# A change to a kernel

A Trainium2 kernel in raw Bass. Each change is traced through the code before it is run; then its result is given, and at the end why.

## The inputs

From the reference program:

~~~python
D_MODEL = 1024
BATCH = 1
SEQ = 256
DEPTH = 2
N_HEADS = 16
HEAD_DIM = D_MODEL // N_HEADS
ATTN_W = N_HEADS * HEAD_DIM
DIL_PAIRS = ((128, 1), (512, 4), (2048, 16))
N_DIL = len(DIL_PAIRS)
BLOCK = 128
KV_RANK = 256
N_IDX_HEADS = 8
IDX_DIM = 64
TOPK_MAX = 256
N_MEM = 256
N_CROSS_HEADS = 4
CROSS_HEAD_DIM = 64
CROSS_WIDTH = N_CROSS_HEADS * CROSS_HEAD_DIM
REL_BUCKETS = 32
REL_MAX_DIST = 2048
D_FF_DENSE = 2816
N_EXPERTS = 8
TOP_K_EXPERTS = 2
D_FF_EXPERT = 3584
RMS_EPS = 1e-6
NEG_INF = -1e30
A_IN = N_DIL * ATTN_W + 2 * ATTN_W + CROSS_WIDTH
B_IN = ATTN_W + KV_RANK + N_IDX_HEADS * IDX_DIM + IDX_DIM + N_IDX_HEADS + CROSS_WIDTH
OUT_IN = ATTN_W + CROSS_WIDTH
N_EVEN = (DEPTH + 1) // 2
N_ODD = DEPTH // 2
kernel_name = "hybrid_dilated_dsa_moe_decoder"
_drawn_inputs = setup_inputs
def setup_inputs(seed: int = 0) -> dict:
    key = jax.random.key(seed)
    ks = iter(jax.random.split(key, 32))
    nrm = lambda shape, fan_in: jax.random.normal(next(ks), shape, jnp.float32) * (fan_in ** -0.5)
    gain = lambda shape: 1.0 + 0.02 * jax.random.normal(next(ks), shape, jnp.float32)
    D = D_MODEL
    return {
        "x": jax.random.normal(next(ks), (BATCH, SEQ, D), jnp.float32),
        "mem": jax.random.normal(next(ks), (BATCH, N_MEM, D), jnp.float32),
        "rel_bias": 0.2 * jax.random.normal(next(ks), (REL_BUCKETS, N_HEADS), jnp.float32),
        "mem_norm": gain((D,)),
        "final_norm": gain((D,)),
        "mixer_norm": gain((DEPTH, D)),
        "ffn_norm": gain((DEPTH, D)),
        "w_mem_kv": nrm((DEPTH, D, 2 * CROSS_WIDTH), D),
        "w_out": nrm((DEPTH, OUT_IN, D), OUT_IN),
        "even_w_in": nrm((N_EVEN, D, A_IN), D),
        "even_w_gate": nrm((N_EVEN, D, D_FF_DENSE), D),
        "even_w_up": nrm((N_EVEN, D, D_FF_DENSE), D),
        "even_w_down": nrm((N_EVEN, D_FF_DENSE, D), D_FF_DENSE),
        "odd_w_in": nrm((N_ODD, D, B_IN), D),
        "odd_kv_norm": gain((N_ODD, KV_RANK)),
        "odd_w_uk": nrm((N_ODD, KV_RANK, N_HEADS, HEAD_DIM), KV_RANK),
        "odd_w_uv": nrm((N_ODD, KV_RANK, N_HEADS, HEAD_DIM), KV_RANK),
        "odd_w_router": nrm((N_ODD, D, N_EXPERTS), D),
        "odd_w_gate": nrm((N_ODD, N_EXPERTS, D, D_FF_EXPERT), D),
        "odd_w_up": nrm((N_ODD, N_EXPERTS, D, D_FF_EXPERT), D),
        "odd_w_down": nrm((N_ODD, N_EXPERTS, D_FF_EXPERT, D), D_FF_EXPERT),
    }
def setup_inputs(seed=0):
    import zlib
    import numpy as np
    out = dict(_drawn_inputs(seed))
    spreads = {}
    factors = {'mem_norm': 4.842, 'final_norm': 2.879, 'odd_kv_norm': 3.261}
    for name, (base, spread) in spreads.items():
        noise = np.random.default_rng([zlib.crc32(name.encode()), seed]).standard_normal(out[name].shape)
        drawn = base * np.exp(spread * noise) if base else spread * noise
        out[name] = __import__('jax').numpy.asarray(drawn.astype(out[name].dtype))
    for name, factor in factors.items():
        out[name] = (out[name] * factor).astype(out[name].dtype)
    return out
~~~

## The kernel

This version passes the check below. Parts that the changes do not touch are left out, as marked.

~~~python
import math
from contextlib import ExitStack
import numpy as np
import concourse.bass as bass
from concourse import mybir
F32 = mybir.dt.float32
F32R = mybir.dt.float32r
I32 = mybir.dt.int32
U32 = mybir.dt.uint32
ALU = mybir.AluOpType
ACT = mybir.ActivationFunctionType
P = 128
D = 1024
DC = D // P
SEQ = 256
TT = SEQ // P
HEADS, HD = 16, 64
PAIRS = HEADS // 2
XPAIRS = 2
NPAIR = PAIRS + XPAIRS
# ... lines 21 to 24 left out
NBR = 3
DIL = ((128, 1), (512, 4), (2048, 16))
BUCKETS, MAX_DIST = 32, 2048
# ... lines 28 to 46 left out
LATE = PAIRS - 1
# ... lines 48 to 54 left out
def distance_buckets(n):
    half = BUCKETS // 2
# ... lines 57 to 109 left out
        last, loaded = [None] * SLOTS, [0] * SLOTS
        def add(key, slot, loads=1):
            self.at[key] = len(self.slot)
            loaded[slot] += loads
            self.previous.append(last[slot])
            self.loads.append(loaded[slot])
            last[slot] = len(self.slot)
            self.slot.append(slot)
# ... lines 118 to 144 left out
class Pair:
    def __init__(self, l, idx, par, span=None):
        self.l, self.idx, self.par = l, idx, par
        self.span = [idx] if span is None else list(span)
        self.g = 2 * idx + par
        gs = [2 * i + par for i in self.span]
        self.cross = gs[0] >= PAIRS
        self.nbr = 1 if self.cross or l else NBR
        self.kind = "cross" if self.cross else ("even", "odd")[l]
        self.mats = 1 if self.cross else self.nbr + 2
        self.gs = gs
# ... lines 156 to 159 left out
    def before(self):
        full = (NBR + 2, 3)[self.l]
        return self.value(lambda g: full * g if g <= PAIRS else full * PAIRS + g - PAIRS)
    def bank(self, m):
        full = (NBR + 2, 3)[self.l]
        g = self.gs[0]
        return 3 + ((full * g if g <= PAIRS else full * PAIRS + g - PAIRS) + m) % 2
def pair_at(l, g):
    return Pair(l, g // 2, g % 2)
def steps(l, engine, one):
    last = PAIRS // 2 - 3
    span = range(0, last + 1)
    with engine.Fori(0, last + 1) as i:
        for par in range(2):
            now = Pair(l, i, par, span)
            nxt = Pair(l, i + (par + 1) // 2, (par + 1) % 2, [k + (par + 1) // 2 for k in span])
            aft = Pair(l, i + 1, par, [k + 1 for k in span])
            one(now, nxt, aft)
    for g in range(2 * (last + 1), NPAIR):
        one(pair_at(l, g), *(pair_at(l, h) if h < NPAIR else None for h in (g + 1, g + 2)))
def build(nc, x, mem, rel_bias, gains, final_norm, consts, w_mem_kv, w_out, even_w_in, even_w_gate,
# ... lines 181 to 205 left out
    with ExitStack() as ctx:
        def sb(name, shape, dt=F32):
            return ctx.enter_context(nc.sbuf_tensor(name, shape, dt))
        def sem(name):
            return ctx.enter_context(nc.semaphore(name))
        ps = ctx.enter_context(nc.psum_tensor("ps", [P, 8, 512], F32))
# ... lines 212 to 219 left out
        XH = sb("XH", [P, TT, D])
        h_two = sb("h_two", [P, DC, 2, SEQ], F32R)
        h_hi, h_lo = h_two[:, :, 0, :], h_two[:, :, 1, :]
        m_hi = sb("m_hi", [P, NPAIR, SEQ], F32R)
        m_lo = sb("m_lo", [P, NPAIR, SEQ], F32R)
# ... lines 225 to 232 left out
        qT = sb("qT", [P, 2, NBR, SEQ])
        kT = sb("kT", [P, 2, SEQ])
        vT = sb("vT", [P, SEQ])
        vN = sb("vN", [P, TT, P])
        kx = sb("kx", [P, 2 * XPAIRS, SEQ])
        vx = sb("vx", [P, 2 * XPAIRS, TT, P])
# ... lines 239 to 250 left out
        nar = vT[0:8, :]
        ebuf = qT[0:HEADS, :, :, :].rearrange("h r b n -> h (r b n)")[:, 0:384]
# ... lines 253 to 265 left out
        qflat = qT[:, :, :, :].rearrange("p r b n -> p (r b n)")
        fgr = qflat[:, 0:512].rearrange("p (r n) -> p r n", r=2)
        fcp = (qflat[:, 768:1024], qflat[:, 1280:1536])
        diag, spread = qflat[:, 512:512 + SEQ], qflat[:, 1024:1024 + SEQ]
        fsg = z[:, 0:512].rearrange("p (r n) -> p r n", r=2)
        fh = pr[:, 0:512].rearrange("p (r n) -> p r n", r=2)
        f_hi, f_lo = c_hi, c_lo
        esg, eh = qT[:, :, :, :].rearrange("p r b n -> p (r b n)")[:, 0:WIDE], pr[:, 0:WIDE]
        e_all = h_two[:, :, :, :].rearrange("p c s n -> p (c s n)").rearrange("p (s r k n) -> p s r k n", s=2, r=2, k=WIDE // P)
        e_hi, e_lo = e_all[:, 0, :, :, :], e_all[:, 1, :, :, :]
# ... lines 276 to 281 stand in the diff
        SGT = kiT[:, :]
        lg, sel, gate_e, oh0, oh1 = (rt[:, i:i + 16].rearrange("p (t k) -> p t k", t=2)
                                     for i in (0, 16, 32, 48, 64))
        top8 = rt[:, 80:96].rearrange("p (t k) -> p t k", t=2)
        idxf = rt[:, 96:112].rearrange("p (t k) -> p t k", t=2)
        slot1 = rt[:, 112:128].rearrange("p (t k) -> p t k", t=2)
        assert COLS <= 12
        slotc = rt[:, 128:152].rearrange("p (t k) -> p t k", t=2)
# ... lines 290 to 299 left out
        s_con, s_rel, s_idn, s_gns, s_one = map(sem, ("consts_in", "rel_in", "ident_in", "gains_in", "one_ready"))
        s_x, s_mem = ([sem(f"{n}{t}_in") for t in range(TT)] for n in ("x", "mem"))
        s_e, s_eb, s_scrw, s_bias, s_bm = map(sem, ("rel_rows", "rel_rows_sb", "rows_out", "bias_in", "bias_masked"))
        s_ss, s_ms, s_sd, s_rstd, s_xh, s_ntr, s_nhi, s_nlo = map(
            sem, ("sum_squares", "mean_square", "root", "rstd", "normalised", "norm_turned", "norm_hi", "norm_lo"))
        s_nma = sem("mean_square_part")
        s_gs, s_us, s_gc, s_uc = map(sem, ("gate_summed", "up_summed", "gate_half_copied", "up_half_copied"))
        s_xrow, s_diag, s_rb, s_rbe, s_gr = map(
            sem, ("routed_rows", "rstd_diagonal", "rstd_spread", "rstd_spread_sb", "gate_scaled"))
        s_xr, s_row0 = map(sem, ("residual_added", "row_quarter_complete"))
        s_raw = [sem(f"raw_in{s}") for s in range(SLOTS)]
        s_hi, s_lo, s_used = map(sem, ("unit_hi", "unit_lo", "unit_used"))
        names = ("evacuated", "turned_v", "values", "scores", "scores_read", "masked", "max", "exp",
# ... lines 313 to 318 stand in the diff
            sem, ("latent_chain", "latent_turned", "latent_hi", "latent_lo", "idx_scores", "idx_relu", "idx_added",
                  "keys_chosen", "topk_chain"))
        s_cnt, s_nar, s_lg, s_ex2, s_rch, s_sl, s_rank, s_tab = map(
            sem, ("counts_read", "narrow_sb", "logits", "gate_exp", "route_chain", "chosen", "ranked", "passes_known"))
        s_ring = [sem(f"ring_in{s}") for s in range(RING)]
        s_S, s_gat, s_ghi, s_glo, s_sgt, s_sgte = map(
            sem, ("pick_ready", "gathered", "tokens_hi", "tokens_lo", "put_turned", "putT"))
        s_added, s_turn = map(sem, ("sums_settled", "pool_turn"))
        s_im, s_idx, s_saved, s_rows, s_put, s_xback, s_now = map(
            sem, ("index_summed", "index_ready", "rows_saved", "rows_fetched", "rows_added", "x_back", "row_now_set"))
        s_silu, s_h, s_ht, s_ehi, s_elo, s_y, s_cmb, s_xadd = map(
            sem, ("silu_done", "hidden", "hidden_turned", "hidden_hi", "hidden_lo", "y_out", "combined", "x_added"))
        s_fin, s_out, s_fgin = map(sem, ("final", "stored", "final_gain_in"))
        s_yt, s_qss, s_fma, s_fms, s_fsd, s_frs, s_fg = map(
            sem, ("last_y_half", "quarter_squares", "final_mean_part", "final_mean", "final_root", "final_rstd",
# ... lines 334 to 340 left out
        def views(pair, hh):
            n0 = SEQ if pair.cross else P
            w = n0 + SEQ
            o = 512 * hh if pair.nbr == 1 else 0
            zs = zq if pair.nbr == NBR and hh else z
            return (zs[:, o:o + pair.nbr * w].rearrange("p (b s) -> p b s", b=pair.nbr),
                    pr[:, o:o + pair.nbr * w].rearrange("p (b s) -> p b s", b=pair.nbr), n0)
        def score_columns(pair, hh, t, b0, b1):
            if pair.nbr == 1:
                n0 = SEQ if pair.cross else P
# ... lines 351 to 355 left out
            else:
                src = ps[:, pair.bank(pair.nbr), hh * SEQ:(hh + 1) * SEQ]
# ... lines 358 to 360 left out
        def one_bank(pair):
            return pair.kind == "even" or pair.gs[-1] >= LATE
        def turned(pair, hh):
            return ps[:, 5 if hh == 0 or one_bank(pair) else 7, :]
        def probs(pair, hh):
            if pair.kind == "even":
                return (pn[:, 0:CAUSAL], pr[:, 0:CAUSAL])[hh]
            return pr[:, 512 * hh:512 * hh + (512 if pair.cross else CAUSAL)]
        def probs_turned(pair, hh):
            second = selm[:, :] if pair.kind == "even" else zq[:, 0:512]
# ... lines 371 to 373 left out
        def mem_bank(l, values):
            return ps[:, ((3, 4), (2, 7))[l][values], :]
# ... lines 376 to 385 left out
        def outs(split_unit, now, place):
            if isinstance(now.g, int):
# ... lines 388 to 393 left out
        def _(sp):
            def load(i, first, units, src, n=UNIT):
                prev = [U.previous[u] for u in units]
                if prev[0] is not None:
                    sp.wait_ge(s_lo, along(i, first, [p + 1 for p in prev]))
                slot = U.slot[units[0]]
                dst = raw[slot][:, 0:n].rearrange("p (c n) -> p c n", c=src.shape[1])
                sp.dma_start(dst, src).then_inc(s_raw[slot], 16)
            def mat(pair, m):
                l, g = pair.l, pair.g
                if pair.cross:
                    col = (Q_X, O_X)[l] + (g - PAIRS) * P
# ... lines 406 to 412 left out
            def stream_loads(l):
                span = range(1, PAIRS // 2)
                load_pair(pair_at(l, 0))
                load_pair(pair_at(l, 1))
                with sp.Fori(1, PAIRS // 2) as i:
                    for par in range(2):
                        load_pair(Pair(l, i, par, span))
                for key in late_units(l):
                    if key[0] == "pair":
                        load_pair(pair_at(l, key[2]))
# ... lines 423 to 427 left out
            for t in range(TT):
                sp.dma_start(XH[:, t, :], mem_d[:, t, :]).then_inc(s_mem[t], 16)
# ... lines 430 to 452 left out
            for half in range(2):
                dst = raw[U.slot[u]].rearrange("p (c n) -> p c n", c=DC)[:, :, half * HD:(half + 1) * HD]
                sp.dma_start(dst, w_in[1][:, :, O_KI:O_KI + HD]).then_inc(s_raw[U.slot[u]], 16)
# ... lines 456 to 461 left out
            def half_load(i, e):
# ... lines 463 to 469 left out
                dst = ring[s].rearrange("p (c n) -> p c n", c=src.shape[1])
                sp.dma_start(dst, src).then_inc(s_ring[s], 16)
            def half_free(i, before):
                sp.wait_ge(s_lo, before + 2 * (i - RING) + 2)
            load(0, 0, [U.at[("router", 0)]], w_router, NARROW)
            sp.wait_ge(s_at[1]["scores_read"], 2 * PAIRS + 1)
# ... lines 476 to 483 left out
            sp.wait_ge(s_at[1]["mixed"], 2 * NPAIR + 1)
# ... lines 485 to 499 left out
            for t in range(TT):
                sp.wait_ge(s_fin, 2 * t + 2)
                sp.dma_start(out_d[:, t, :], XH[:, t, :]).then_inc(s_out, 16)
            sp.wait_ge(s_out, 16 * TT)
        @block.gpsimd
        def _(pool):
# ... lines 506 to 519 left out
            def mask_pair(g, par, first):
                if not first:
                    pool.wait_ge(s_at[0]["probs"], 2 * g - 2)
                for b in range(NBR):
                    m = con[:, C_MASK + b * 256:C_MASK + (b + 1) * 256].rearrange("p (o s) -> p o s", o=1)
                    nc.gpsimd.tensor_tensor(bmp[:, par, :, b, :], bias[:, bass.ds(2 * g, 2), :],
# ... lines 526 to 528 left out
            with pool.Fori(1, PAIRS // 2) as i:
                for par in range(2):
                    mask_pair(2 * i + par, par, False)
# ... lines 532 to 537 left out
            save(token_rows, XH, 2)
# ... lines 539 to 559 left out
        def _(pe):
            mm, tr = nc.tensor.matmul, nc.tensor.transpose
            def mm3(dst, a, b, start, stop, **kw):
                mm(dst, a[0], b[0], start=start, stop=False, **kw)
                mm(dst, a[0], b[1], start=False, stop=False, **kw)
                return mm(dst, a[1], b[0], start=False, stop=stop, **kw)
# ... lines 566 to 572 left out
            HS, MS, CS = (h_hi, h_lo), (m_hi, m_lo), (c_hi, c_lo)
            def tok(t):
                return slice(t * P, (t + 1) * P)
            def keep_warm(n, bank):
                two = h_two[:, 0, :, :].rearrange("p s n -> p (s n)")
                for _ in range(n):
                    mm(ps[:, bank, :], h_hi[:, 0, 0:P], two, start=True, stop=True)
            def norm_turn(k):
                for c in range(DC):
                    if DC * k + c >= 4:
                        pe.wait_ge(s_nlo, DC * k + c - 3)
                    if c % (DC // 2) == 0:
                        if k in PLAIN:
                            pe.wait_ge(s_xr, XR[k] - 1 + c // (DC // 2))
                        else:
                            pe.wait_ge(s_xh, XH_AT[k] + TT + TT * (c // (DC // 2)))
                    for t in range(TT):
                        last = tr(norm_bank(c)[:, tok(t)], (X if k in PLAIN else XH)[:, t, c * P:(c + 1) * P], ident)
                    last.then_inc(s_ntr, 1)
            def product(dst, w, src, kc, norm=None):
                for c in range(kc):
                    if norm is not None:
# ... lines 595 to 600 stand in the diff
                if not (isinstance(n, int) and n < 2):
                    pe.wait_ge(S["evacuated"], n - 1)
                if pair.l == 0 and m == 0 and norm is None:
                    pe.wait_ge(S["third_read"], PAIRS if pair.cross else pair.g)
                src, kc = (CS, RC) if pair.kind == "odd" and m > 0 else (HS, DC)
# ... lines 606 to 611 stand in the diff
                pe.wait_ge(S["evacuated"], pair.before() + pair.mats)
                for t in range(TT):
                    last = tr(value_bank(pair)[:, tok(t)], vT[:, tok(t)], ident)
                last.then_inc(S["turned_v"], 1)
            def keys(pair):
                return kx[:, pair.l * XPAIRS + pair.gs[0] - PAIRS, :] if pair.cross else kT[:, pair.par, :]
            def scores(pair):
                S = s_at[pair.l]
                pe.wait_ge(S["evacuated"], pair.before() + (1 if pair.cross else pair.nbr + 1))
                pe.wait_ge(S["scores_read"], 2 * pair.g + 1)
                k = keys(pair)
                if pair.nbr == 1:
                    turns = [[(0, 0), (1, 0)]] * 2
                else:
                    turns = [[(1, 2), (0, 0), (0, 1), (0, 2), (1, 0), (1, 1)], [(1, 0), (0, 0), (0, 1), (0, 2), (1, 1), (1, 2)]]
                for i in range(len(turns[0])):
                    for hh in range(2):
                        t, b = turns[hh][i]
                        r = slice(HD * hh, HD * hh + HD)
                        if (hh, b) == (1, 2) and t:
                            pe.wait_ge(S["third_left"], pair.g + 1)
                        last = mm(score_columns(pair, hh, t, b, b + 1)[:, 0, :], qT[r, pair.par, b, tok(t)],
                                  k[r, 0:SEQ if pair.cross or t else P], start=True, stop=True)
                        if (hh, b) == (0, 2) and t:
                            last.then_inc(S["third_left"], 1)
                        if i == len(turns[0]) - 1:
                            last.then_inc(S["scores"], 1)
            def turn_probs(pair, hh):
                S = s_at[pair.l]
                pe.wait_ge(S["probs"], 2 * pair.g + hh + 1)
                pe.wait_ge(S["probsT"], 2 * pair.g + 1 + (hh if one_bank(pair) else 0))
                if pair.kind == "even" and not hh:
                    pe.wait_ge(S["values"], pair.g + 1)
                for a, b in ([(0, 0), (1, 2), (2, 1), (3, 3)] if pair.cross else [(0, 0), (1, 1), (2, 2)]):
                    last = tr(turned(pair, hh)[:, tok(b)], probs(pair, hh)[:, tok(a)], ident)
                last.then_inc(S["probs_turned"], 1)
            def mix(pair):
                S = s_at[pair.l]
                pe.wait_ge(S["probsT"], 2 * pair.g + 3)
                pe.wait_ge(S["mix_lo"], pair.g + 1)
                if not pair.cross:
                    pe.wait_ge(S["values"], pair.g + 1)
                v = (vx[:, pair.l * XPAIRS + pair.gs[0] - PAIRS, :, :] if pair.cross else vN[:, :, :])
                for t in range(TT):
                    for hh in range(2):
                        h = slice(HD * hh, HD * hh + HD)
                        n0 = 0 if pair.cross else P * t
                        last = mm(ps[h, 6, n0:SEQ], v[:, t, h], probs_turned(pair, hh)[:, SEQ * t:SEQ * (t + 1) - n0],
                                  start=(t == 0), stop=(t == TT - 1))
                        if t == TT - 1:
                            last.then_inc(S["mixed"], 1)
            def out_unit(l, ch):
                if ch == 0:
                    pe.wait_ge(s_at[l]["evacuated"], pair_at(l, NPAIR - 1).before() + 1)
                    pe.wait_ge(s_at[l]["scores_read"], 2 * PAIRS + 1)
                    if l == 0:
                        pe.wait_ge(s_at[l]["third_read"], PAIRS)
                    else:
                        pe.wait_ge(s_at[l]["values"], PAIRS)
                pe.wait_ge(s_at[l]["mix_lo"], ch + 2)
                w = split(0, 0, [U.at[("out", l, ch)]], 1)
                for t in range(TT):
                    for hf in range(2):
                        last = mm3(out_banks(t)[:, hf, :], part(MS, A_, ch, tok(t)),
                                   part(w, A_, 0, slice(hf * 512, (hf + 1) * 512)), ch == 0, ch == NPAIR - 1,
                                   skip_group_check=True)
                        if ch == NPAIR - 1 and (t, hf) != (1, 1):
                            last.then_inc(s_row0, 1)
                last.then_inc(s_used, 1)
            def step(now, nxt, aft):
                l = now.l
                def p(*ms):
                    for m in ms:
                        if m < nxt.mats:
                            project(nxt, m)
                if isinstance(now.g, int) and now.g >= LATE:
                    ahead = {LATE: ((), (0,)), LATE + 1: ((1, 2), (3,)), LATE + 2: ((4, 5), (6,))}[now.g]
                    if not now.cross:
                        project(nxt, 0)
# ... lines 691 to 696 left out
                    if nxt is not None:
                        scores(nxt)
# ... lines 699 to 701 left out
                if not now.cross:
# ... lines 703 to 707 left out
                scores(nxt)
                p(4)
                mix(now)
            def stream(l, norm=None, behind_queries=None):
                pe.sem_inc(s_at[l]["mixed"], 1)
                pe.sem_inc(s_at[l]["probs_turned"], 1)
                first = pair_at(l, 0)
                for m in range(first.mats):
                    project(first, m, norm if m == 0 else None)
                    if m == 0 and behind_queries is not None:
# ... lines 718 to 720 left out
                scores(first)
                steps(l, pe, step)
                for ch in range(LATE, NPAIR):
                    out_unit(l, ch)
            pe.wait_ge(s_one, 2)
            for _ in range(8):
                mm(ps[:, 3, 0:SEQ], zq[:, 0:P], zq[:, 0:SEQ], start=True, stop=True)
            pe.wait_ge(s_rel, 32)
            mm(ps[0:HEADS, 2, 0:384], relb[:, :], con[0:BUCKETS, C_HOT:C_HOT + 384], start=True, stop=True).then_inc(s_e, 1)
            pe.wait_ge(s_idn, 16)
            norm_turn(NORM_MEM)
            for n in range(8):
# ... lines 733 to 736 left out
                for k in range(2):
                    c = 2 * q + k
                    if l == 0:
                        pe.wait_ge(s_nlo, DC * NORM_MEM + c + 1)
                    for j in range(XPAIRS):
                        mm3(mem_bank(l, 0)[:, j * SEQ:(j + 1) * SEQ], part(w, A_, k, tok(j)), part(MS, A_, c, A_),
                            c == 0 and j == 0, c == DC - 1, skip_group_check=True)
                    for t in range(TT):
                        last = mm3(mem_bank(l, 1)[:, t * SEQ:(t + 1) * SEQ], part(MS, A_, c, tok(t)),
                                   part(w, A_, k, slice(XPAIRS * P, 2 * XPAIRS * P)),
                                   c == 0 and t == 0, c == DC - 1, skip_group_check=True)
                last.then_inc(s_used, 1)
# ... lines 749 to 753 left out
            def ffn_unit(i, first, ns, start=False, stop=False, norm=None):
                kind, c0 = FFN[ns[0]]
                c = along(i, first, [FFN[n][1] for n in ns])
                w = split(i, first, [U.at[("ffn", n)] for n in ns], 1 if kind == "down" else DC)
                par = c0 % 2
                if kind == "down":
                    pe.wait_ge(s_fa, c + 1)
                    for t in range(TT):
                        for hf in range(2):
                            last = mm3(ps[:, 2 * t + hf, :], part((f_hi, f_lo), A_, par, tok(t)),
                                       part(w, A_, 0, slice(hf * 512, (hf + 1) * 512)), start, stop, skip_group_check=True)
                            if stop and (t, hf) != (1, 1):
                                last.then_inc(s_row0, 1)
                    last.then_inc(s_used, 1)
                    return
# ... lines 769 to 782 stand in the diff
            mm(ps[:, 0, 0:SEQ], ones, diag, start=True, stop=True).then_inc(s_rb, 1)
            for n in range(2, 8):
                ffn_unit(0, 0, [n], start=FFN[n] == ("down", 0))
            span = range(1, FFN_LOOPS)
            with pe.Fori(1, FFN_LOOPS) as i:
                for k in range(6):
                    ffn_unit(i, 1, [2 + 6 * b + k for b in span])
            for n in range(2 + 6 * FFN_LOOPS, len(FFN)):
# ... lines 791 to 793 left out
            w = split(0, 0, [U.at[("idx", IDX_KEY)]], DC)
            product(ps[:, 2, 0:SEQ], w, HS, DC, NORM_MIX1)
            def narrow(u, sb_count):
                product(ps[0:8, 7, 0:SEQ], split(0, 0, [u], DC, NARROW), HS, DC, NORM_FFN1 if sb_count == 2 else None)
# ... lines 798 to 802 left out
            for j in range(4):
                w = split(0, 0, [U.at[("idx", IDX_Q + j)]], DC)
                product(ps[:, 3 + j // 2, (j % 2) * SEQ:(j % 2 + 1) * SEQ], w, HS, DC)
            turning = narrow(U.at[("idx", IDX_W)], 1)
            next(turning)
            def latent(n):
                w = split(0, 0, [U.at[("idx", IDX_C + n)]], 4)
                for t in range(TT):
                    for c in range(4):
                        last = mm3(ps[:, 5 + t, 0:RANK], part(HS, A_, 4 * n + c, tok(t)), part(w, A_, c, A_),
                                   n == 0 and c == 0, n == 1 and c == 3, skip_group_check=True)
                last.then_inc(s_used, 1)
            for h in range(IDX_HEADS):
# ... lines 816 to 821 left out
                mm(ps[:, h % 2, 0:P], qiT[r, h // 2, 0:P], kiT[r, 0:P], start=True, stop=True)
                mm(ps[:, h % 2, P:CAUSAL], qiT[r, h // 2, P:SEQ], kiT[r, :], start=True, stop=True).then_inc(s_isc, 1)
# ... lines 824 to 842 left out
            mm(ps[:, 6, 0:8], tri, sel[:, 0, :], start=True, stop=True)
            mm(ps[:, 6, 8:16], ones, sel[:, 0, :], start=True, stop=False)
            mm(ps[:, 6, 8:16], tri, sel[:, 1, :], start=False, stop=True)
            mm(ps[:, 6, 16:24], ones, sel[:, 0, :], start=True, stop=False)
            mm(ps[:, 6, 16:24], ones, sel[:, 1, :], start=False, stop=True).then_inc(s_rank, 1)
            def gather_first():
# ... lines 849 to 851 left out
                for c in range(DC):
                    for t in range(TT):
                        last = mm(ps[:, gather_bank(c), (c % 4) * P:(c % 4 + 1) * P], XH[:, t, c * P:(c + 1) * P], Sg[:, t, :],
# ... lines 855 to 857 left out
            def gather(p):
                pe.wait_ge(s_rows, 16 * p)
                for c in range(DC):
# ... lines 861 to 863 left out
            def index(p):
                pe.wait_ge(s_S, p + 1)
                for t in range(TT):
                    last = mm(ps[:, 6, 0:2], Sg[:, t, :], known[:, t, :], start=(t == 0), stop=(t == TT - 1))
                last.then_inc(s_im, 1)
            def combine_last():
# ... lines 870 to 874 left out
                for t in range(TT):
                    for hf in range(2):
                        if t == 0:
                            pe.wait_ge((s_y, s_yt)[hf], (n_pass + 1, 1)[hf])
                        mm(ps[:, (6, 0)[t] + hf, :], SGT[:, tok(t)], ysb[:, hf * 512:(hf + 1) * 512],
                           start=True, stop=True).then_inc(s_cmb, 1)
            def expert_unit(u, p):
# ... lines 882 to 905 left out
                last.then_inc(s_used, 1)
# ... lines 907 to 917 left out
            with pe.Fori(0, n_pass) as p:
                for u in range(PASS_UNITS):
                    if u in (0, DC // 2):
                        pe.wait_ge(s_glo, 2 * p + 1 + 2 * u // DC)
# ... lines 922 to 935 left out
        def _(act):
            A = nc.scalar.activation
            def hi(i, first, units, n=UNIT):
# ... lines 939 to 941 left out
                if prev[0] is not None:
                    act.wait_ge(s_used, along(i, first, [p + 1 for p in prev]))
                nc.scalar.copy(w_hi[:, slot, 0:n], raw[slot][:, 0:n]).then_inc(s_hi, 1)
            def hi_mat(pair, m):
                if pair is not None and not pair.cross and m < pair.mats:
                    hi(pair.idx, pair.span[0], pair.unit(m), width(pair, m))
            def norm_stats(k):
                src = XH if k == NORM_MEM else X
# ... lines 950 to 974 left out
            def norm_hi(k):
                act.wait_ge(s_gns, 16)
                dst = m_hi if k == NORM_MEM else h_hi
                for c in range(DC):
                    act.wait_ge(s_ntr, DC * k + c + 1)
                    A(dst[:, c, :], norm_bank(c), ACT.Copy,
                      scale=gn[:, GCOL[k] + c:GCOL[k] + c + 1]).then_inc(s_nhi, 1)
            def evac(pair, m):
                S = s_at[pair.l]
# ... lines 984 to 989 stand in the diff
                    act.wait_ge(S["mixed"], 2 * pair.g - 1)
                if not pair.cross and m == pair.nbr + 1 and not (isinstance(pair.g, int) and pair.g < 1):
                    act.wait_ge(S["turned_v"], pair.g)
                dst = qT[:, pair.par, m, :] if m < pair.nbr else kT[:, pair.par, :] if m == pair.nbr else vT[:, :]
                nc.scalar.copy(dst, ps[:, pair.bank(m), 0:SEQ]).then_inc(S["evacuated"], 1)
            def exps(pair, hh):
                S = s_at[pair.l]
                act.wait_ge(S["max"], 2 * pair.g + hh + 1)
                if pair.kind == "even" and hh:
                    act.wait_ge(S["summed"], 2 * pair.g + 1)
                zv, pv, n0 = views(pair, hh)
                for t, (a, b) in enumerate(((0, n0), (n0, n0 + SEQ))):
                    last = A(pv[:, :, a:b], zv[:, :, a:b], ACT.Exp, bias=nmx[:, hh, t:t + 1], accum_out=den[:, hh, t:t + 1])
                last.then_inc(S["exp"], 1)
            def probsT(pair, hh):
                S = s_at[pair.l]
                act.wait_ge(S["probs_turned"], 2 * pair.g + hh + 2)
                act.wait_ge(S["mixed"], 2 * pair.g + 1)
                n = 512 if pair.cross else CAUSAL
                nc.scalar.copy(probs_turned(pair, hh)[:, 0:n], turned(pair, hh)[:, 0:n]).then_inc(S["probsT"], 1)
            def step(now, nxt, aft):
                S = s_at[now.l]
                def e(m):
                    if now.gs[-1] < LATE:
                        evac(nxt, m)
                    elif not now.cross and m < XPAIRS:
                        evac((nxt, aft)[m], 0)
                def values():
                    if not now.cross:
                        act.wait_ge(S["turned_v"], now.g + 1)
                        nc.scalar.copy(vN[:, :, :].rearrange("p t n -> p (t n)"), value_bank(now)).then_inc(S["values"], 1)
# ... lines 1021 to 1023 left out
                if now.kind == "even":
# ... lines 1025 to 1028 left out
                    values()
# ... lines 1030 to 1041 left out
                else:
                    exps(now, 1)
                    e(0)
                    values()
# ... lines 1046 to 1054 left out
                act.wait_ge(S["mixed"], 2 * now.g + 3)
                nc.scalar.copy(m_hi[:, bass.ds(now.g, 1), :].rearrange("p o n -> p (o n)"), ps[:, 6, 0:SEQ]).then_inc(S["mix_hi"], 1)
                outs(hi, now, 5)
            def stream(l, done):
                act.sem_inc(s_at[l]["probsT"], 1)
                a, b = pair_at(l, 0), pair_at(l, 1)
# ... lines 1061 to 1068 left out
            nc.scalar.copy(ebuf, ps[0:HEADS, 2, 0:384]).then_inc(s_eb, 1)
            hi(0, 0, [U.at[("mem", 0)]])
            norm_hi(NORM_MEM)
            def mem_out(l):
                act.wait_ge(s_used, U.at[("mem", 4 * l + 3)] + 1)
                two = slice(XPAIRS * l, XPAIRS * (l + 1))
                nc.scalar.copy(kx[:, two, :].rearrange("p j n -> p (j n)"), mem_bank(l, 0)).then_inc(s_me, 1)
                nc.scalar.copy(vx[:, two, :, :], mem_bank(l, 1).rearrange("p (t j n) -> p j t n", t=TT, j=XPAIRS)).then_inc(s_me, 1)
# ... lines 1077 to 1085 left out
            for m in range(3):
                hi_mat(pair_at(0, 0), m)
# ... lines 1088 to 1094 left out
            def half_copy(i, first, ns):
# ... lines 1096 to 1099 left out
                act.wait_ge(s_used, along(i, first, [U.at[("ffn", n)] + 1 for n in ns]))
                if c0:
                    act.wait_ge((s_gs, s_us)[k], along(i, first, [FFN[n][1] for n in ns]))
                nc.scalar.copy(fcp[k], ps[:, (4, 6)[k] + c0 % 2, SEQ:2 * SEQ]).then_inc((s_gc, s_uc)[k], 1)
# ... lines 1104 to 1135 left out
            def narrow_out(u, count):
                act.wait_ge(s_used, u + 1)
                nc.scalar.copy(nar, ps[0:8, 7, 0:SEQ]).then_inc(s_nar, 1)
            act.wait_ge(s_used, U.at[("idx", IDX_KEY)] + 1)
            nc.scalar.copy(kiT[:, :], ps[:, 2, 0:SEQ])
            for j in range(2):
                act.wait_ge(s_used, U.at[("idx", IDX_Q + 2 * j + 1)] + 1)
                nc.scalar.copy(qiT[:, 2 * j:2 * j + 2, :].rearrange("p a n -> p (a n)"), ps[:, 3 + j, :]).then_inc(s_qie, 1)
# ... lines 1144 to 1150 left out
            act.wait_ge(s_used, U.at[("idx", IDX_C + 1)] + 1)
# ... lines 1152 to 1163 left out
            def expert_hi(u, p):
# ... lines 1165 to 1167 left out
                act.wait_ge(s_used, PASS_UNITS * p + BASE + u - SLOTS + 1)
                nc.scalar.copy(w_hi[:, slot, :], ring[s][:, (u % 2) * UNIT:(u % 2 + 1) * UNIT]).then_inc(s_hi, 1)
# ... lines 1170 to 1173 left out
            for t in range(TT):
                A(XH[:, t, :], X[:, t, :], ACT.Copy, scale=rstd[:, t:t + 1]).then_inc(s_xrow, 1)
# ... lines 1176 to 1192 left out
            def y_out(p, n=D):
                act.wait_ge(s_used, PASS_UNITS * p + BASE)
# ... lines 1195 to 1198 left out
            def one_pass(p, last):
                for u in range(SLOTS, PASS_UNITS):
                    v = u - SLOTS
                    kind, j, q = ORDER[v]
                    if kind == "gate" and v == last_unit(kind, j):
                        act.wait_ge(s_used, PASS_UNITS * p + BASE + v + 1)
# ... lines 1205 to 1238 left out
            A(XH[:, 1, 0:512], X[:, 1, 0:512], ACT.Copy, scale=frs[:, 1:2]).then_inc(s_fin, 1)
        @block.vector
        def _(dve):
            V = nc.vector
            def rest(dst, src, lead):
                return V.tensor_tensor(dst, src, lead.bitcast(F32), ALU.subtract)
# ... lines 1245 to 1251 left out
            def lo_mat(pair, m):
                if pair is not None and not pair.cross and m < pair.mats:
                    lo(pair.idx, pair.span[0], pair.unit(m), width(pair, m))
            def rest_scaled(dst, src, gain, lead):
                return V.scalar_tensor_tensor(out=dst, in0=src, scalar=gain, in1=lead.bitcast(F32),
# ... lines 1257 to 1261 left out
            def norm_rows(k):
                src = XH if k == NORM_MEM else X
# ... lines 1264 to 1277 left out
                if k == NORM_MIX0:
                    dve.wait_ge(s_ntr, DC)
                for hf in range(2):
                    q = slice(hf * 512, (hf + 1) * 512)
                    for t in range(TT):
                        V.tensor_scalar(XH[:, t, q], src[:, t, q], rstd[:, t:t + 1], None, ALU.mult).then_inc(s_xh, 1)
            def norm_lo(k):
                hi_, lo_ = (m_hi, m_lo) if k == NORM_MEM else (h_hi, h_lo)
                for c in range(DC):
                    dve.wait_ge(s_nhi, DC * k + c + 1)
                    rest_scaled(lo_[:, c, :], norm_bank(c), gn[:, GCOL[k] + c:GCOL[k] + c + 1],
                                hi_[:, c, :]).then_inc(s_nlo, 1)
            def read_scores(pair, hh, t, b0, b1):
                zv, pv, n0 = views(pair, hh)
                dst = zv[:, b0:b1, (0, n0)[t]:(n0, n0 + SEQ)[t]]
                src = score_columns(pair, hh, t, b0, b1)
                if pair.cross:
                    return V.tensor_scalar(dst, src, SCALE, None, ALU.mult)
                cols = slice(P, SEQ) if t == 0 else slice(0, SEQ)
                add = bmp[:, pair.par, hh, b0:b1, cols] if pair.l == 0 else bias[:, bass.ds(2 * pair.g + hh, 1), cols]
                return V.scalar_tensor_tensor(out=dst, in0=src, scalar=SCALE, in1=add, op0=ALU.mult, op1=ALU.add)
            def head_scores(pair):
                S = s_at[pair.l]
                if pair.kind == "even":
                    dve.wait_ge(s_bm, NBR * pair.g + NBR)
                    dve.wait_ge(S["scores"], 2 * pair.g + 2)
                    read_scores(pair, 0, 1, 2, 3)
                    read_scores(pair, 1, 1, 2, 3).then_inc(S["third_read"], 1)
                for hh in range(2):
                    n = 2 * pair.g + hh
                    zv, pv, n0 = views(pair, hh)
                    dve.wait_ge(S["scores"], n + 1)
                    read_scores(pair, hh, 0, 0, pair.nbr)
                    read_scores(pair, hh, 1, 0, min(pair.nbr, 2)).then_inc(S["scores_read"], 1)
                    dve.wait_ge(S["scores_read"], n + 2)
                    if pair.kind == "odd":
                        V.tensor_tensor(zv[:, 0, :], zv[:, 0, :], selm[:, :], ALU.add).then_inc(S["masked"], 1)
                        dve.wait_ge(S["masked"], n + 1)
# ... lines 1316 to 1321 stand in the diff
                zv, pv, n0 = views(pair, hh)
                dve.wait_ge(S["exp"], n + 1)
                V.reciprocal(rden[:, hh, :], den[:, hh, :]).then_inc(S["dve_rden"], 1)
                src = pv[:, 0, :]
                if pair.nbr == NBR:
                    if hh:
                        dve.wait_ge(S["probs"], n)
# ... lines 1329 to 1334 left out
                if pair.kind == "even" and not hh:
                    dve.wait_ge(S["probs_turned"], n + 1)
                for t, (a, b) in enumerate(((0, n0), (n0, n0 + SEQ))):
                    last = V.tensor_scalar(probs(pair, hh)[:, a:b], src[:, a:b], rden[:, hh, t:t + 1], None, ALU.mult)
                last.then_inc(S["probs"], 1)
            def step(now, nxt, aft):
                S = s_at[now.l]
                if now.l == 0:
                    head_probs(now, 0)
# ... lines 1344 to 1354 stand in the diff
                    outs(lo_now, now, 0)
                    if now.cross and nxt is not None:
                        head_scores(nxt)
                    lo_mat(aft, 0)
                    outs(lo_now, now, 1)
                    lo_mat(aft, 1)
                    lo_mat(aft, 2)
                    outs(lo_now, now, 2)
                if nxt is not None and not now.cross:
                    head_scores(nxt)
                if nxt is not None and now.l == 1:
# ... lines 1366 to 1371 stand in the diff
                outs(lo_now, now, 5)
            def stream(l):
                dve.sem_inc(s_at[l]["scores_read"], 1)
                dve.sem_inc(s_at[l]["mix_lo"], 1)
                if l == 1:
                    choose_keys()
                else:
# ... lines 1379 to 1384 stand in the diff
                    head_probs(pair_at(l, 0), 0)
                steps(l, dve, step)
            def residual(n, need, banks):
                for t in range(TT):
                    for hf in range(2):
                        if (t, hf) != (1, 1):
                            dve.wait_ge(s_row0, 3 * (n - 1) + 2 * t + hf + 1)
                        else:
                            dve.wait_ge(s_used, need)
# ... lines 1394 to 1409 left out
            residual(1, U.at[("out", 0, NPAIR - 1)] + 1, out_banks)
# ... lines 1411 to 1422 left out
            def hidden(i, first, ns):
# ... lines 1424 to 1426 left out
                par = c0 % 2
                c = along(i, first, [FFN[n][1] for n in ns])
                dve.wait_ge(s_used, along(i, first, [U.at[("ffn", n)] + 1 for n in ns]))
                if kind == "gate":
# ... lines 1431 to 1433 left out
                    V.tensor_tensor(fgr[:, par, :], fcp[0], ps[:, 4 + par, 0:SEQ], ALU.add).then_inc(s_gs, 1)
                    dve.wait_ge(s_gs, c + 1)
                    V.tensor_tensor(fgr[:, par, :], fgr[:, par, :], spread, ALU.mult).then_inc(s_gr, 1)
                    return
                dve.wait_ge(s_uc, c + 1)
                V.tensor_tensor(fh[:, par, :], fcp[1], ps[:, 6 + par, 0:SEQ], ALU.add).then_inc(s_us, 1)
                dve.wait_ge(s_us, c + 1)
                dve.wait_ge(s_fs, c + 1)
                V.tensor_tensor(fh[:, par, :], fh[:, par, :], fsg[:, par, :], ALU.mult).then_inc(s_fh, 1)
                dve.wait_ge(s_fh, along(i, first, [2 * FFN[n][1] + 1 for n in ns]))
                V.tensor_tensor(fh[:, par, :], fh[:, par, :], spread, ALU.mult).then_inc(s_fh, 1)
                dve.wait_ge(s_fh, along(i, first, [2 * FFN[n][1] + 2 for n in ns]))
                V.tensor_copy(f_hi[:, par, :], fh[:, par, :]).then_inc(s_fhi, 1)
                dve.wait_ge(s_fhi, c + 1)
                rest(f_lo[:, par, :], fh[:, par, :], f_hi[:, par, :]).then_inc(s_fa, 1)
# ... lines 1449 to 1487 left out
            def meanwhile(k):
                if k == 2:
                    lo_mat(pair_at(1, 0), 0)
# ... lines 1491 to 1642 left out
            def one_pass(p, last):
                for u in range(SLOTS, PASS_UNITS):
                    v = u - SLOTS
                    kind, j, q = ORDER[v]
                    if kind == "up" and v == last_unit(kind, j):
                        dve.wait_ge(s_silu, NT * p + j + 2)
                        dve.wait_ge(s_used, PASS_UNITS * p + BASE + v + 1)
# ... lines 1650 to 1682 left out
            dve.wait_ge(s_used, PASS_UNITS * n_pass + BASE)
# ... lines 1684 to 1741 left out
~~~

## The check

Each version is built for the chip and then run in the instruction-level simulator with its race detector on. The run must end, and the outputs must be finite and agree with the reference within bounds. A version can fail by a data race, a semaphore race, a deadlock, NaN or inf, wrong values, a read of memory that it has not written, or a refusal by the build. The simulator fills memory that was never written with NaN and refuses most reads of bytes that still belong to an earlier tile.

## Change 1, to the kernel above

~~~diff
--- before.py
+++ after.py
@@ -276,6 +276,7 @@
         g_hi = m_hi[:, 0:4, :].rearrange("p c n -> p (c n)").rearrange("p (c n) -> p c n", c=DC)
         g_lo = m_lo[:, 0:4, :].rearrange("p c n -> p (c n)").rearrange("p (c n) -> p c n", c=DC)
         ysb = z[:, 0:D]
+        half = XH[:, 0, 0:512].rearrange("p (r n) -> p r n", r=2)
         fin_gain = qiT[:, :, :].rearrange("p c n -> p (c n)")
         Sg = pn[:, 0:256].rearrange("p (t s) -> p t s", t=TT)
         picked = XH[:, 0, :]
@@ -313,6 +314,7 @@
                  "added", "summed", "third_left", "third_read", "probs", "probs_turned", "probsT", "mixed", "mix_hi", "mix_lo", "dve_rden")
         s_at = [{n: sem(f"{n}{l}") for n in names} for l in range(2)]
         s_me = sem("mem_evacuated")
+        s_half = sem("half_copied")
         s_fs, s_fh, s_fhi, s_fa = map(sem, ("ffn_silu", "ffn_hidden", "ffn_hidden_hi", "ffn_hidden_lo"))
         s_wi, s_qie, s_wie = map(sem, ("idx_weights_turned", "idx_qk_sb", "idx_weights_sb"))
         s_cch, s_ctr, s_chi, s_clo, s_isc, s_rl, s_acc, s_sel, s_tk = map(
@@ -595,6 +597,15 @@
                         pe.wait_ge(s_nlo, DC * norm + c + 1)
                     last = mm3(dst, part(w, A_, c, A_), part(src, A_, c, A_), c == 0, c == kc - 1)
                 last.then_inc(s_used, 1)
+            def wide_product(dst, w, norm=None):
+                for k in range(DC):
+                    if norm is not None:
+                        pe.wait_ge(s_nlo, DC * norm + k + 1)
+                    mm(dst, w[0][:, k, :], h_two[:, k, :, :].rearrange("p s n -> p (s n)"),
+                       start=k == 0, stop=k == DC - 1, skip_group_check=True)
+                    last = mm(dst[:, 0:SEQ], w[1][:, k, :], h_hi[:, k, :], start=False, stop=k == DC - 1,
+                              skip_group_check=True)
+                last.then_inc(s_used, 1)
             def project(pair, m, norm=None):
                 S = s_at[pair.l]
                 n = pair.before() + m
@@ -606,6 +617,9 @@
                 if src is CS:
                     pe.wait_ge(s_clo, RC)
                 w = split(pair.idx, pair.span[0], pair.unit(m), kc, width(pair, m))
+                if pair.kind == "even":
+                    wide_product(ps[:, pair.bank(m), :], w, norm)
+                    return
                 product(ps[:, pair.bank(m), 0:SEQ], w, src, kc, norm)
             def turn_values(pair):
                 S = s_at[pair.l]
@@ -769,14 +783,7 @@
                 if c0 >= 2:
                     pe.wait_ge(s_gs if kind == "gate" else s_us, c - 1)
                 bank = (4 if kind == "gate" else 6) + par
-                for k in range(DC):
-                    if norm is not None:
-                        pe.wait_ge(s_nlo, DC * norm + k + 1)
-                    mm(ps[:, bank, :], w[0][:, k, :], h_two[:, k, :, :].rearrange("p s n -> p (s n)"),
-                       start=k == 0, stop=k == DC - 1, skip_group_check=True)
-                    last = mm(ps[:, bank, 0:SEQ], w[1][:, k, :], h_hi[:, k, :], start=False, stop=k == DC - 1,
-                              skip_group_check=True)
-                last.then_inc(s_used, 1)
+                wide_product(ps[:, bank, :], w, norm)
             ffn_unit(0, 0, [0], norm=NORM_FFN0)
             ffn_unit(0, 0, [1])
             pe.wait_ge(s_diag, 1)
@@ -984,6 +991,12 @@
                 if pair is None or m >= pair.mats:
                     return
                 act.wait_ge(s_used, along(pair.idx, pair.span[0], [u + 1 for u in pair.unit(m)]))
+                if pair.kind == "even":
+                    n = pair.before() + m
+                    if not (isinstance(n, int) and n < 2):
+                        act.wait_ge(S["evacuated"], n - 1)
+                    nc.scalar.copy(half[:, (3 + pair.bank(m)) % 2, :], ps[:, pair.bank(m), SEQ:2 * SEQ]).then_inc(s_half, 1)
+                    return
                 if pair.gs[0] == NPAIR - 1:
                     act.wait_ge(S["scores"], 2 * (pair.g - 2) + 2)
                 elif not (isinstance(pair.g, int) and pair.g < 2):
@@ -1316,6 +1329,16 @@
                     for t, (a, b) in enumerate(((0, n0), (n0, n0 + SEQ))):
                         last = V.tensor_reduce(nmx[:, hh, t:t + 1], zv[:, :, a:b], mybir.AxisListType.XY, ALU.max, negate=True)
                     last.then_inc(S["max"], 1)
+            def halves(pair, m):
+                S = s_at[0]
+                dve.wait_ge(s_half, pair.before() + m + 1)
+                if not (isinstance(pair.g, int) and pair.g < 2):
+                    dve.wait_ge(S["mixed"], 2 * pair.g - 1)
+                if m == pair.nbr + 1 and not (isinstance(pair.g, int) and pair.g < 1):
+                    dve.wait_ge(S["turned_v"], pair.g)
+                dst = qT[:, pair.par, m, :] if m < pair.nbr else kT[:, pair.par, :] if m == pair.nbr else vT[:, :]
+                V.tensor_tensor(dst, half[:, (3 + pair.bank(m)) % 2, :], ps[:, pair.bank(m), 0:SEQ],
+                                ALU.add).then_inc(S["evacuated"], 1)
             def head_probs(pair, hh):
                 S = s_at[pair.l]
                 n = 2 * pair.g + hh
@@ -1344,11 +1367,18 @@
                 def low(m):
                     lo_mat(aft, m)
                     outs(lo_now, now, m)
+                def add(m):
+                    if now.gs[-1] < LATE:
+                        halves(nxt, m)
                 if now.kind == "even":
+                    add(0)
                     low(0)
+                    add(1)
                     low(1)
                     head_probs(now, 1)
+                    add(2)
                     low(2)
+                    add(3)
                     low(3)
                 else:
                     head_probs(now, 1)
@@ -1366,6 +1396,7 @@
                     head_probs(nxt, 0)
                 if now.kind == "even":
                     low(4)
+                    add(4)
                 dve.wait_ge(S["mix_hi"], now.g + 1)
                 rest(m_lo[:, bass.ds(now.g, 1), :].rearrange("p o n -> p (o n)"), ps[:, 6, 0:SEQ],
                      m_hi[:, bass.ds(now.g, 1), :].rearrange("p o n -> p (o n)")).then_inc(S["mix_lo"], 1)
@@ -1379,6 +1410,8 @@
                     for m in range(pair_at(l, 0).mats):
                         lo_mat(pair_at(l, 0), m)
                 for m in range(pair_at(l, 1).mats):
+                    if l == 0:
+                        halves(pair_at(l, 0), m)
                     lo_mat(pair_at(l, 1), m)
                 head_scores(pair_at(l, 0))
                 if l == 1:
~~~

### Trace

1. Hunks in order.
- `half`: a view of `XH[:, 0, 0:512]`, two 256-column slots per partition.
- `s_half`: a new semaphore.
- `wide_product`: 16 matmuls over a whole bank, reading `h_two` and `h_hi`, then `s_used` +1.
- `project`: even pairs use it on bank 3 or 4.
- FFN: its inline block becomes a call.
- ACT `evac`: for even pairs it copies only columns 256 to 511 into `half` and increments `s_half`.
- DVE `halves`: adds columns 0 to 255 to `half`, writes qT, kT or vT, and increments `evacuated`.
- DVE `step`: calls `add(0..4)`. DVE `stream`: calls `halves(pair 0, m)`.

2. Arithmetic. The wide matmul puts w_hi·h_hi in columns 0:256 and w_hi·h_lo in 256:512. The second adds w_lo·h_hi to 0:256. The sum of the halves is the three terms of `mm3`. The start at k=0 covers the whole bank and nothing later restarts it, so the bits hold. The output is 512 fp32, exactly one bank. The FFN call has the same body as the removed lines, its norm waits and `s_used` included. This closes.

3. Operand legality. `V.tensor_tensor(dst, half, ps)` has one PSUM input and one SBUF input, which VectorE allows. The ACT copy goes from PSUM to fp32 SBUF. Legal.

4. Are the `half` bytes free? XH holds the normalised rows of NORM_MIX0, read by the PE transposes. The first copy waits on `s_used` of pair 0's unit 0, whose product waits for `s_nlo` of all eight chunks, each behind its transpose. The printed later XH users (among them `save`, FFN-side rows, `picked`) come after layer 0's stream. Closed on the printed lines.

5. Slots. With n = 5g+m, the bank is 3 + n%2 and the slot (3+bank)%2 is n%2. Inside the Fori g rises by 2, n by 10, so parity is fixed. ACT waits `evacuated >= n-1` before writing slot n%2: the add of unit n-2 has finished reading. DVE waits `s_half >= n+1`. For n=0,1 there is no predecessor. For n=12 (g=2, m=2) ACT waits for 11, and units 0..10 are added. Correct.

6. The bank's second half against the third-branch scores. `score_columns` uses both halves of `bank(pair.nbr)`. Pair g writes them after `evacuated >= 5g+4`, so unit 5g+3 is added and its upper half was copied before that. The next product in that bank is pair g+1, m=0, which waits `third_read >= g+1`. Closed.

7. WAR on destinations. `halves` carries the same `mixed >= 2g-1` and `turned_v >= g` waits that ACT had. `ebuf` overlays qT. DVE's first write follows ACT's first `s_half`, so any ACT wait on its consumer is inherited; those lines are left out.

8. Is there a cycle? DVE in a step runs add(0), low(0), add(1), low(1), head_probs(now,1). add(0) needs ACT's copy and PE's `project(nxt,0)`, whose weights were split one step earlier by `lo_mat(aft, m)`. `scores(nxt)` needs adds 0..3, all before `head_scores(nxt)`. `p(4)` needs add(2). `add(4)` comes after `head_probs(nxt, 0)`, and `turn_values(nxt)` in the next step needs it. No cycle shows; the exact place of `p(1)` beside `turn_probs` is left out.

9. Who increments `evacuated0` now? DVE does it for units 0..39 (pairs 0..7). Cross pairs 8 and 9 still take ACT's old path: `nc.scalar.copy(dst, ...).then_inc(S["evacuated"], 1)`, units 40 and 41. Is ACT's increment for unit 40 ordered after DVE's for unit 39?
- DVE issues unit 39 as `add(4)` in step 6, after `head_scores(7)`, `head_probs(7,0)` and `low(4)`.
- PE in step 6 ends `scores(7)`, `p(4)`, `mix(6)`. Step 7 begins with `project(nxt, 0)`, that is pair 8, n=40. It waits `evacuated >= 39` (units 0..38) and `third_read >= 8`. The latter comes from `head_scores(7)`, before `add(4)`. Neither requires unit 39.
- ACT's evac(8,0) waits on `s_used` and `mixed >= 15`, which is mix(6). mix(6) waits on probsT, `mix_lo >= 7` and `values >= 7`, none of them behind `add(4)` of step 6.

10. Could something else order them? ACT ends step 6 with the `mix_hi` copy, and DVE waits on that after `add(4)`, the opposite direction. exps(7,1) waits `max` and `summed >= 15`, both from DVE work before `add(4)`. `values()` for pair 7 would order them, since it waits `turned_v >= 8`, hence `evacuated >= 40`. The odd branch shows `e(0)` ahead of `values()`. In the even branch the four lines before `values()` are left out, so e(0)'s place is not printed. The split of pair 8's unit goes through `outs` or the late units, also left out. If it ran on DVE after `add(4)` it would order the two; DVE calls it in `low(m)` of step 6 if it keeps the place of `aft`, before `add(4)`.

11. Consequence without that order. Count 39 can become 40 by ACT's unit 40 or by DVE's unit 39. `turn_values(7)` waits for 40 and then transposes vT, which only unit 39 writes. `project(9,0)`, n=41, waits for 40 and overwrites bank 4, which unit 39's add still reads. So one wait can be met by increments of two engines. With the old code both came from ACT's FIFO and the counts were exact. The first thing broken is the wait itself; the stale vT or bank overlap follows from it.

12. Other places. `s_half` has ACT as its only writer. `stream` on DVE runs halves(0,m) before each `lo_mat(1,m)`, after pair 0's splits, so PE's products for pair 0 are fed. Layer 1 takes none of the new branches, since its kind is odd or cross.

13. Weighing. Values, slots and banks close. The handover at pair 7 to pair 8 puts two unordered engines on `evacuated0`, with `turn_values(7)` waiting on the ambiguous count. The forecast is a semaphore race; the remaining doubt is an ordering hidden in the omitted lines of the even ACT step and of the late splits.

Verdict before the run: it fails with a semaphore race (chance of passing: 26 in 100).

### Result

The version failed with a data race.

~~~text
RaceCondition: Single-core race (core 0)
READ(vT) without proper synchronization with prior op WRITE(vT) which is DVE instruction #279, but this READ is only synchronized with DVE instructions through #273.
Prior Instruction I-8255 : DVE TensorTensor wait:S[turned_v0]>=7 out=[dt.float32@vT_set:[[256, 128], [1, 256]]] in=[dt.float32@XH_set+256:[[2048, 128], [1, 256]], dt.float32@ps_set+2048:[[4096, 128], [1, 256]]] op=AluOpType.add  update:S[evacuated0]++1
Current Instruction I-2794 :  PE Matmult wait:S[evacuated0]>=40 out=[dt.float32@ps_set+2560:[[4096, 128], [1, 128]]] in=[dt.float32@con_set:[[1924, 128], [1, 128]], dt.float32@vT_set:[[256, 128], [1, 128]]] start_tensor_calc=True stop_tensor_calc=True is_transpose=True tile_size=(128, 128) tile_position=(0, 0) 
~~~

## Trying a fix

Steps 9 to 11 found this. The PE transpose's `wait:S[evacuated0]>=40` was met with ACT's unit 40 standing in for DVE's `wait:S[turned_v0]>=7` add, DVE #279, so vT is covered only through #273. ACT must wait for count 40 before its own increment.

~~~diff
--- before.py
+++ after.py
@@ -998,4 +998,6 @@
                     nc.scalar.copy(half[:, (3 + pair.bank(m)) % 2, :], ps[:, pair.bank(m), SEQ:2 * SEQ]).then_inc(s_half, 1)
                     return
+                if pair.l == 0 and pair.gs[0] == PAIRS:
+                    act.wait_ge(S["evacuated"], pair.before())
                 if pair.gs[0] == NPAIR - 1:
                     act.wait_ge(S["scores"], 2 * (pair.g - 2) + 2)
~~~

ACT's first increment of `evacuated0` now follows all 40 of DVE's, so `turn_values(7)` and `project(9,0)` get an exact count; units 40 and 41 stay in ACT's order. The new risk is a cycle, but DVE's `add(4)` of step 6 needs only ACT work of step 6, while the new wait stands in step 7. A fault later in the kernel, around the reused XH bytes, could still have been hidden. Chance of passing: 85 in 100.

The patched version passed the check.

The run confirms that ACT's wait for 40 before unit 40 orders its increment behind DVE's unit 39; the patched version was not run on a chip. The patch cures the fault and keeps the change. It gives up an overlap: ACT's queue stops there until `add(4)` is done. The forecast's "needs only ACT work of step 6" guessed at left-out ACT and DVE lines. The message does not name ACT, and the place of `e(0)` in the even branch is left out; that ACT's increment filled the count rests on the count itself and on the patched version passing.

## Why change 1 failed

A count proves a particular write only if no other increment can fill it. The rule comes from counting the increments in the code. Before the change ACT made every one in queue order, so the count named the unit. The Trainium skill's architecture page says engines synchronize only through semaphores, so a chip could transpose a stale or partly written vT when ACT is ahead (not run).

The trace in hindsight. Steps 9 and 11 reached the cause; step 13 then gave the wrong class. Step 11 said "The first thing broken is the wait itself; the stale vT or bank overlap follows from it". It assumed, without checking, that the checker reports the ambiguous count before the access it fails to protect. Its own facts already formed a data race: `V.tensor_tensor(dst, ...)` writes vT, `tr(value_bank(pair)[:, tok(t)], vT[:, tok(t)], ident)` reads it, and nothing orders the two.

Step 11's second hazard, `project(9,0)` overwriting bank 4, rests on the same count. No message names it, and the place of that product on PE is left out. If it was open, the patched version closes it too, because ACT cannot supply the fortieth increment.

Steps 8 and 9 put `head_probs(nxt, 0)` before `add(4)`, but that call stands under `now.l == 1`. In layer 0 `head_probs(now, 0)` opens the next step. Step 10's "both from DVE work before `add(4)`" is therefore likely false for `summed >= 15`, whose increment is in a left-out line: that wait would order the two only if ACT's `e(0)` came after it.

Step 1 also misdescribed `wide_product`: of its 16 matmuls eight cover the whole bank and eight write columns 0 to 255, as step 2 has it. This did not affect the forecast.

To carry over. When a change moves some of a semaphore's increments to another engine, list every remaining incrementer and test each wait that its increment could fill with that increment arriving first. If the wait guards a buffer that the late engine writes, name that write and read too, as a possible data race beside the semaphore race.
